# A change to a kernel

A Trainium2 kernel in raw Bass. Each change is traced through the code before it is run; then its result is given, and at the end why.

## The inputs

From the reference program:

~~~python
D_MODEL = 1024
BATCH = 1
SEQ = 256
DEPTH = 2
D_FF = 2816
D_MIX = D_MODEL
POOL_CH = D_MIX // 2
POOL_WINDOWS = (2, 4, 8, 16)
POOL_GROUPS = len(POOL_WINDOWS)
POOL_GC = POOL_CH // POOL_GROUPS
CONV_CH = D_MIX - POOL_CH
CONV_WIDTH = 31
AB_IN = POOL_CH + 2 * CONV_CH
SGU_CH = D_MIX
SGU_HEADS = 8
SGU_HC = SGU_CH // SGU_HEADS
CHUNK = 128
N_EVEN = (DEPTH + 1) // 2
N_ODD = DEPTH // 2
EPS = 1e-6
kernel_name = "hybrid_pool_conv_sgu_macaron"
_drawn_inputs = setup_inputs
def setup_inputs(seed: int = 0) -> dict:
    key = jax.random.key(seed)
    ks = iter(jax.random.split(key, 32))
    def nrm(shape, scale):
        return jax.random.normal(next(ks), shape, jnp.float32) * scale
    def gain(shape):
        return 1.0 + nrm(shape, 0.05)
    return {
        "x": nrm((BATCH, SEQ, D_MODEL), 1.0),
        "ffn1_norm": gain((DEPTH, D_MODEL)),
        "ffn1_w_in": nrm((DEPTH, D_MODEL, 2 * D_FF), D_MODEL ** -0.5),
        "ffn1_w_out": nrm((DEPTH, D_FF, D_MODEL), D_FF ** -0.5),
        "mix_norm": gain((DEPTH, D_MODEL)),
        "ffn2_norm": gain((DEPTH, D_MODEL)),
        "ffn2_w_in": nrm((DEPTH, D_MODEL, 2 * D_FF), D_MODEL ** -0.5),
        "ffn2_w_out": nrm((DEPTH, D_FF, D_MODEL), D_FF ** -0.5),
        "ab_w_in": nrm((N_EVEN, D_MODEL, AB_IN), D_MODEL ** -0.5),
        "pool_w": nrm((N_EVEN, POOL_GROUPS, POOL_GC, POOL_GC), POOL_GC ** -0.5),
        "pool_b": nrm((N_EVEN, POOL_GROUPS, POOL_GC), 0.02),
        "pool_scale": 0.5 + nrm((N_EVEN, POOL_CH), 0.05),
        "conv_w": nrm((N_EVEN, CONV_WIDTH, CONV_CH), CONV_WIDTH ** -0.5),
        "conv_b": nrm((N_EVEN, CONV_CH), 0.02),
        "conv_ln_g": gain((N_EVEN, CONV_CH)),
        "conv_ln_b": nrm((N_EVEN, CONV_CH), 0.02),
        "ab_w_out": nrm((N_EVEN, D_MIX, D_MODEL), D_MIX ** -0.5),
        "sgu_w_in": nrm((N_ODD, D_MODEL, 2 * SGU_CH), D_MODEL ** -0.5),
        "sgu_ln_g": gain((N_ODD, SGU_CH)),
        "sgu_ln_b": nrm((N_ODD, SGU_CH), 0.02),
        "sgu_w": nrm((N_ODD, SGU_HEADS, CHUNK, CHUNK), CHUNK ** -0.5),
        "sgu_b": 1.0 + nrm((N_ODD, SGU_HEADS, CHUNK), 0.05),
        "sgu_w_out": nrm((N_ODD, SGU_CH, D_MODEL), SGU_CH ** -0.5),
        "final_norm": gain((D_MODEL,)),
    }
def setup_inputs(seed=0):
    import zlib
    import numpy as np
    out = dict(_drawn_inputs(seed))
    spreads = {}
    factors = {'pool_b': 7.805,
     'conv_b': 3.172,
     'conv_ln_b': 6.462,
     'sgu_ln_g': 3.727,
     'sgu_ln_b': 8.0,
     'sgu_b': 3.485}
    for name, (base, spread) in spreads.items():
        noise = np.random.default_rng([zlib.crc32(name.encode()), seed]).standard_normal(out[name].shape)
        drawn = base * np.exp(spread * noise) if base else spread * noise
        out[name] = __import__('jax').numpy.asarray(drawn.astype(out[name].dtype))
    for name, factor in factors.items():
        out[name] = (out[name] * factor).astype(out[name].dtype)
    return out
~~~

## The kernel

This version passes the check below. Parts that the changes do not touch are left out, as marked.

~~~python
from contextlib import ExitStack
import concourse.bass as bass
from concourse import mybir
ALU = mybir.AluOpType
ACT = mybir.ActivationFunctionType
F32 = mybir.dt.float32
F32R = mybir.dt.float32r
I32 = mybir.dt.int32
# ... lines 9 to 15 stand in the diff
RAW = 3
RING = 6
def at(count, per, i):
    return count if i is None else i * per + count
def hybrid_trunk(nc, x, ffn1_norm, ffn1_w_in, ffn1_w_out, mix_norm, ffn2_norm, ffn2_w_in, ffn2_w_out,
                 ab_w_in, pool_w, pool_b, pool_scale, conv_w, conv_b, conv_ln_g, conv_ln_b, ab_w_out,
                 sgu_w_in, sgu_ln_g, sgu_ln_b, sgu_w, sgu_b, sgu_w_out, final_norm, out):
    _, T, D = x.shape
    TT = T // P
    KD = D // P
    FF = ffn1_w_out.shape[1]
# ... lines 27 to 29 left out
    TAPS = conv_w.shape[1]
    CT = CONV_CH // P
    G = len(POOL_WINDOWS)
    HEADS = sgu_w.shape[1]
    HALF = D // 2
# ... lines 35 to 37 left out
    stages = [("ffn", ffn1_w_in[0], ffn1_w_out[0], ffn1_norm[0]), ("mix0", None, None, mix_norm[0]),
              ("ffn", ffn2_w_in[0], ffn2_w_out[0], ffn2_norm[0]),
              ("ffn", ffn1_w_in[1], ffn1_w_out[1], ffn1_norm[1]), ("mix1", None, None, mix_norm[1]),
              ("ffn", ffn2_w_in[1], ffn2_w_out[1], ffn2_norm[1])]
    gains = [s[3] for s in stages] + [final_norm]
# ... lines 43 to 46 left out
    base, fill0, ffn0, unit0, gated0 = [0], [0], [0], [0], [0]
    for kind, *_ in stages:
        base.append(base[-1] + slabs_of[kind])
        fill0.append(fill0[-1] + banks_of[kind])
        ffn0.append(ffn0[-1] + (STEPS if kind == "ffn" else 0))
        unit0.append(unit0[-1] + units_of[kind])
        gated0.append(gated0[-1] + gated_of[kind])
# ... lines 54 to 60 stand in the diff
            order += ["taps", "columns"]
        if kind == "mix0":
            order += [("pooled", 0), ("pooled", 1), ("pool", 0), ("pool", 1), "var", "spread"]
        if kind == "mix1":
            order += [("spatial_w", 0), ("spatial_w", 1)] + [("spatial", j) for j in range(4)]
    small = {name: n for n, name in enumerate(order)}
    with ExitStack() as ctx:
        def sb(name, shape, dt=F32):
            return ctx.enter_context(nc.sbuf_tensor(name, shape, dt))
        def sem(name):
            return ctx.enter_context(nc.semaphore(name))
        raw = sb("raw", [P, RAW, SLAB])
        w_hi = sb("w_hi", [P, RING, SLAB], F32R)
        w_lo = sb("w_lo", [P, RING, SLAB], F32R)
        xres = sb("xres", [P, TT, D])
        xs = sb("xs", [P, TT, D])
        xn_hi = sb("xn_hi", [P, KD, T], F32R)
        xn_lo = sb("xn_lo", [P, KD, T], F32R)
        act_hi = sb("act_hi", [P, KD, T], F32R)
        act_lo = sb("act_lo", [P, KD, T], F32R)
        sgh = sb("sgh", [P, 2, 2, T])
        gain = sb("gain", [P, 2, D])
        scratch = sb("scratch", [P, 6144])
# ... lines 84 to 89 stand in the diff
        minus_half = sb("minus_half", [P, TT])
        cnt_i = sb("cnt_i", [P, 16], I32)
        share = sb("share", [P, G, 16])
        pool_bias = sb("pool_bias", [P, G])
        warm = sb("warm", [P, 1])
# ... lines 95 to 99 left out
        CONSTS = 11
        ga = ctx.enter_context(nc.psum_tensor("ga", [P, 2, T], F32))
        ub = ctx.enter_context(nc.psum_tensor("ub", [P, 2, T], F32))
        row = [b[:, :, :].rearrange("p a b -> p (a b)") for b in (ga, ub)]
        acc = [[ctx.enter_context(nc.psum_tensor(f"acc{t}{h}", [P, HALF], F32)) for h in range(2)]
               for t in range(TT)]
        tp = [ctx.enter_context(nc.psum_tensor(f"tp{b}", [P, 512], F32)) for b in range(2)]
# ... lines 107 to 122 left out
        y = xs[:, 0, :].rearrange("p (c t) -> p c t", c=CT)
        yc = xs[:, 1, :].rearrange("p (c t) -> p c t", c=CT)
        sq = sgh[:, :, :, :].rearrange("p a b t -> p (a b) t")
# ... lines 126 to 131 stand in the diff
        uT = scratch[:, 0:KD * T].rearrange("p (k t) -> p k t", k=KD)
        ln_g = scratch[:, 2048:2048 + D]
        ln_b = scratch[:, 3072:3072 + D]
# ... lines 135 to 148 stand in the diff
        first_out = sem("first_out")
        first_rows = sem("first_rows")
        gated = sem("gated")
        hidden_full = sem("hidden_full")
        ga_free = sem("ga_free")
        ub_free = sem("ub_free")
        h_hi_done = sem("h_hi_done")
        h_done = sem("h_done")
        consts = sem("consts")
# ... lines 158 to 160 left out
        x_ready = sem("x_ready")
        ms_ready = sem("ms_ready")
        eps_ready = sem("eps_ready")
        rstd_ready = sem("rstd_ready")
        xs_ready = sem("xs_ready")
        small_full = sem("small_full")
        small_free = sem("small_free")
        xn_hi_ready = sem("xn_hi_ready")
# ... lines 169 to 189 left out
        scaled = [sem(f"scaled{h}") for h in range(2)]
# ... lines 191 to 193 left out
        def _(sp):
            def load(n, dst, src, i=None):
                if n >= RAW or i is not None:
                    sp.wait_ge(lo_split, at(n - RAW + 1, RING, i))
                for a in range(2):
                    sp.dma_start(dst(raw[:, n % RAW, :])[a], src[a]).then_inc(raw_landed[n % RAW], 16)
# ... lines 200 to 203 left out
            def load_in(n, w, o, i=None):
                src = in_view(w)[:, :, o:o + WIDTH]
                load(n, lambda slab: whole(slab, WIDTH), (src[:, 0:KD // 2], src[:, KD // 2:]), i)
            def load_out(n, w, c, i=None):
                src = out_view(w)[:, c, :]
                load(n, lambda slab: whole(slab, D), (src[:, 0:1], src[:, 1:2]), i)
            def load_rows(n, w, half, o, i=None):
                src = in_view(w)[:, 4 * half:4 * half + 4]
                def columns(slab):
                    both = slab.rearrange("p (c n) -> p c n", n=WIDE)
# ... lines 214 to 221 stand in the diff
                    .then_inc(gain_landed[k % 2], 16)
            def in_view(w):
                return w.rearrange("(c p) n -> p c n", p=P)
            def out_view(w):
                return w.rearrange("(c p) n -> p c n", p=P)
            def pair(o, other, i=None):
# ... lines 228 to 244 stand in the diff
                            for a in range(2):
                                load_rows(n + a, w_in, a, pair(s * WIDTH, FF, i), run)
                            load_out(n + 2, w_out, bass.ds(i * 4 + 2 * (s - 1), 2), run)
                    turn(0, None)
                    if k == 0:
                        sp.dma_start(pw, pool_w[0].rearrange("g c d -> c g d")).then_inc(mix0_landed, 16)
                        sp.dma_start(tap_rows, conv_w[0]).then_inc(mix0_landed, 16)
# ... lines 252 to 255 left out
                        for r, src in enumerate(rows):
                            sp.dma_start(col_rows[r * CT:(r + 1) * CT, :], src).then_inc(mix0_landed, 16)
# ... lines 258 to 286 left out
                else:
# ... lines 288 to 292 left out
                    sp.wait_ge(slab_used, b)
# ... lines 294 to 298 left out
            for t in range(TT):
                for h in range(2):
                    sp.wait_ge(scaled[h], t + 1)
                    sp.dma_start(out[0, t * P:(t + 1) * P, h * HALF:(h + 1) * HALF],
                                 xs[:, t, h * HALF:(h + 1) * HALF]).then_inc(out_landed, 16)
# ... lines 304 to 320 stand in the diff
                for lo, hi in ((0, 2), (2, 3)):
                    part = window[:, :, lo:hi, :].rearrange("p g b t -> p g (b t)")
                    pool.affine_select(out=part, in_=part, compare_op=ALU.is_ge, fill=0.0, base=0,
                                       pattern=[[0, G], [1, (hi - lo) * P]], channel_multiplier=-1)\
# ... lines 325 to 341 left out
            def root(lo, hi):
# ... lines 343 to 345 left out
                pool.tensor_tensor(rstd[:, lo:hi], ms_eps[:, lo:hi], minus_half[:, lo:hi], ALU.pow)\
                    .then_inc(rstd_ready, 1)
            for k in range(len(stages) + 1):
# ... lines 349 to 352 left out
                kind = stages[k][0] if k < len(stages) else None
                if kind == "mix0":
                    root(0, TT)
                if kind == "mix1":
                    pool.wait_ge(spatial_landed, 16)
                    pool.affine_select(out=spatial_w, in_=spatial_w, compare_op=ALU.is_ge, fill=0.0, base=0,
                                       pattern=[[0, HEADS], [-1, P]], channel_multiplier=1)\
                        .then_inc(mask_ready, 1)
                    root(0, TT)
# ... lines 362 to 376 stand in the diff
                    split(nxt)
# ... lines 378 to 398 stand in the diff
                    act.wait_ge(x_ready, 4 * (last - 1) + 2 * t + h + 1)
                    c, o = slice(h * HALF, (h + 1) * HALF), (2 * t + h) * HALF
                    act.activation(scratch[:, o:o + HALF], xres[:, t, c], ACT.Square, scale=float(D) ** -0.5,
                                   accum_out=ms[:, t, h:h + 1]).then_inc(ms_ready, 1)
                act.wait_ge(gained, 2 * t + 2)
                act.wait_ge(rstd_ready, ROOTS - 1 + t)
                act.activation(xs[:, t, HALF:], xs[:, t, HALF:], ACT.Copy, scale=rstd[:, t:t + 1])\
                    .then_inc(scaled[1], 1)
            def gate(n, f, func, i=None, per=2):
                act.wait_ge(slab_used, at(n + 1, RING, i))
# ... lines 409 to 445 stand in the diff
                    n = b + 2 + 3 * (STEPS - 3)
# ... lines 447 to 454 stand in the diff
                        n += 2
                elif kind == "mix0":
                    gate_rows(0, b, r, f, ACT.Sigmoid)
# ... lines 458 to 460 left out
                    act.wait_ge(small_full, n + 1)
                    act.wait_ge(consts, CONSTS)
                    act.activation(conv_in[:, 0:2, LEAD:], tp[n % 2][:, :].rearrange("p (j t) -> p j t", j=2),
                                   ACT.Copy).then_inc(small_free, 1)
# ... lines 465 to 525 left out
                else:
# ... lines 527 to 537 left out
                    for j in range(4):
                        bank, free = ((ga, ga_free), (ub, ub_free))[j % 2]
                        act.wait_ge(slab_used, b + 5 + j)
                        act.activation(uT[:, 2 * j:2 * j + 2, :], bank[:, :, :], ACT.Gelu).then_inc(free, 1)
# ... lines 542 to 551 left out
        def _(dve):
            nxt = 0
            steps = 0
# ... lines 555 to 568 stand in the diff
                while nxt <= min(n, TOTAL - 1):
                    split(nxt)
                    nxt += 1
# ... lines 572 to 576 left out
            def root_wait(value):
                nonlocal roots
                roots += 1
# ... lines 580 to 599 stand in the diff
                                             in1=gain[:, k % 2, c], op0=ALU.mult, op1=ALU.mult)\
# ... lines 601 to 607 stand in the diff
                                      hi.bitcast(F32), ALU.subtract).then_inc(small_free, 1)
            def final(t):
                last = len(stages)
                if t == 0:
                    dve.wait_ge(first_out, last)
                for h in range(2):
                    if t == 1:
                        if h == 0:
                            dve.wait_ge(half_out, 1)
                        else:
                            dve.wait_ge(slab_used, base[last])
# ... lines 619 to 625 stand in the diff
                    dve.tensor_tensor(xs[:, t, c], xres[:, t, c], gain[:, last % 2, c], ALU.mult)\
                        .then_inc(gained, 1)
                dve.wait_ge(ms_ready, 4 * last + 2 * t + 2)
                root_wait(dve.tensor_scalar(ms_eps[:, t:t + 1], ms[:, t, 0:1], ms[:, t, 1:2], EPS,
                                            ALU.add, ALU.add))
# ... lines 631 to 646 stand in the diff
                                  tp[bank][:, :].rearrange("p (j t) -> p j t", j=2),
# ... lines 648 to 654 stand in the diff
                dve.wait_ge(share_done, G)
                dve.reciprocal(share[:, :, :], share[:, :, :]).then_inc(share_done, 1)
                dve.wait_ge(share_done, G + 1)
# ... lines 658 to 672 stand in the diff
                    with dve.Fori(0, (STEPS - 3) // 2) as i:
                        for j in range(2):
# ... lines 675 to 682 stand in the diff
                    if k == 0:
                        n = small["taps"]
                        dve.wait_ge(small_full, n + 1)
                        dve.tensor_copy(taps[:, :, :],
                                        tp[n % 2][:, 0:CT * TAPS].rearrange("p (c k) -> p c k", c=CT))\
                            .then_inc(small_free, 1)
                        n = small["columns"]
                        dve.wait_ge(small_full, n + 1)
                        dve.tensor_copy(cols[:, :, :], tp[n % 2][:, 0:5 * CT].rearrange("p (r c) -> p r c", c=CT))\
                            .then_inc(small_free, 1)
                        dve.wait_ge(small_free, n + 1)
                        dve.tensor_tensor(pool_bias[:, :], cols[:, 0, :], cols[:, 1, :], ALU.mult)\
                            .then_inc(cols_ready, 1)
                    n = b + 2 + 3 * (STEPS - 3)
# ... lines 697 to 704 stand in the diff
                        n += 2
                elif kind == "mix0":
                    product_rows(0, g, e)
# ... lines 708 to 711 left out
                    last = {}
# ... lines 713 to 824 left out
        def _(pe):
            def three(dst, s_hi, s_lo, m_hi, m_lo, start, stop):
                pe.matmul(dst, s_hi, m_hi, start=start, stop=False)
                pe.matmul(dst, s_hi, m_lo, start=False, stop=False)
                return pe.matmul(dst, s_lo, m_hi, start=False, stop=stop)
            def slab_ready(n, i=None):
                pe.wait_ge(lo_split, at(n + 1, RING, i))
            def slab_in(n, bank, between=None):
                for j in range(2):
                    if between is not None and j == 1:
                        between()
                    for c in range(KD):
                        o = c * WIDTH + j * P
                        mm = three(bank[:, j, :], w_hi[:, n % RING, o:o + P], w_lo[:, n % RING, o:o + P],
                                   xn_hi[:, c, :], xn_lo[:, c, :], c == 0, c == KD - 1)
                return mm
            def rows_in(n, t, half, fresh=None, between=None):
                tok = slice(t * P, (t + 1) * P)
# ... lines 843 to 850 stand in the diff
                    mm = three(row[t], xn_hi[:, c, tok], xn_lo[:, c, tok], w_hi[:, n % RING, o],
                               w_lo[:, n % RING, o], c == 0, c == KD - 1)
                return mm
            def slab_out(n, t, tile, start, stop, between=None, half=None, parts=(0, 1)):
                tok = slice(t * P, (t + 1) * P)
                for c in parts:
                    if between is not None and c == 1:
                        between()
                    for h in range(2):
                        o = slice(c * D + h * HALF, c * D + (h + 1) * HALF)
                        mm = three(acc[t][h][:, :], act_hi[:, tile + c, tok], act_lo[:, tile + c, tok],
                                   w_hi[:, n % RING, o], w_lo[:, n % RING, o], start and c == 0, stop and c == 1)
                        if half is not None and (c, h) == (1, 0):
                            mm.then_inc(half, 1)
                return mm
            def small_bank(name):
                n = small[name]
                if n >= 2:
                    pe.wait_ge(small_free, n - 1)
                return tp[n % 2]
# ... lines 871 to 904 stand in the diff
                    between()
                slab_ready(n + 1, i)
                rows_in(n + 1, 0, 1).then_inc(first_rows, 1)
                rows_in(n + 1, 1, 1).then_inc(slab_used, 1)
            def turned(bank):
                for j in range(2):
                    for t in range(TT):
                        o = j * T + t * P
                        mm = pe.transpose(bank[:, o:o + P], sgh[:, 1, t, j * P:(j + 1) * P], ident[:, :])
                mm.then_inc(hidden_full, 1)
            def hidden(k, f):
                bank = small_bank(("hidden", k))
                pe.wait_ge(ub_free, f + 1)
# ... lines 918 to 929 left out
            def tail(k, slabs, ready, start=None):
                for t in range(TT):
                    for a, (n, tile) in enumerate(slabs):
# ... lines 933 to 937 left out
                        if last and t == TT - 1:
                            if k + 1 < len(stages):
                                between = lambda: transposes(k + 1, 0)
                            else:
                                half = half_out
                        mm = slab_out(n, t, tile, start == n, last, between, half)
                        if t == TT - 1:
                            mm.then_inc(slab_used, 1)
                    if t == 0:
                        mm.then_inc(first_out, 1)
# ... lines 948 to 962 stand in the diff
                        for t in range(TT):
                            mm = slab_out(n, t, 2 * slot, start, False)
                        mm.then_inc(slab_used, 1)
# ... lines 966 to 1124 left out
~~~

## The check

Each version is built for the chip and then run in the instruction-level simulator with its race detector on. The run must end, and the outputs must be finite and agree with the reference within bounds. A version can fail by a data race, a semaphore race, a deadlock, NaN or inf, wrong values, a read of memory that it has not written, or a refusal by the build. The simulator fills memory that was never written with NaN and refuses most reads of bytes that still belong to an earlier tile.

## Change 1, to the kernel above

~~~diff
--- before.py
+++ after.py
@@ -9,7 +9,7 @@
 P = 128
 EPS = 1e-6
 POOL_WINDOWS = (2, 4, 8, 16)
-WARM_UP = 14
+WARM_UP = 4
 SLAB = 2048
 WIDTH = 256
 WIDE = 512
@@ -54,7 +54,8 @@
     TOTAL = base[-1]
     order = []
     for k, (kind, *_) in enumerate(stages):
-        order += [("norm", k, t, h) for t in range(TT) for h in range(2)]
+        order += [("norm", k, t, h) for t in range(TT) for h in range(2)] if k else \
+            [("norm", k, t, h) for h in range(2) for t in range(TT)]
         if kind == "mix0":
             order += [("hidden", k)]
         if k == 0:
@@ -84,6 +85,7 @@
         ident = sb("ident", [P, P])
         ones = sb("ones", [P, P])
         avg = sb("avg", [P, P])
+        gain_cols = sb("gain_cols", [P, KD])
         ms = sb("ms", [P, TT, 2])
         ms_eps = sb("ms_eps", [P, TT])
         rstd = sb("rstd", [P, TT])
@@ -126,6 +128,11 @@
         SHARED = 10
         pe_taps = [(CT - 1, q) for q in range(TAPS)] + [(CT - 2, q) for q in range(TAPS - SHARED, TAPS)]
         DIAGS = 2 * D // P
+        gain_rows = xs[0:KD, 1, HALF:HALF + P]
+        def chunks(t, h):
+            return 8 * h + 4 * t
+        def gain_count(k):
+            return 16 * (k // 2 + k % 2)
         def tap_diag(m):
             half, o = m % DIAGS // KD, m % KD * P
             return (xs if half == 0 else gain)[:, 1, o:o + P]
@@ -135,14 +142,20 @@
         sb_rep = scratch[:, 4096:4096 + HEADS * P].rearrange("p (h s) -> p h s", h=HEADS)
         spatial_wT = scratch[:, 5120:5120 + HEADS * P].rearrange("p (h s) -> p h s", h=HEADS)
         spatial_w = sgh[:, :, :, :].rearrange("p a b t -> p (a b t)").rearrange("p (h s) -> p h s", h=HEADS)
-        x_landed = [sem(f"x_landed{t}") for t in range(TT)]
+        x_landed = [[sem(f"x_landed{t}{h}") for h in range(2)] for t in range(TT)]
+        rows_landed = sem("rows_landed")
+        gain_turned = sem("gain_turned")
+        gain_cols_ready = sem("gain_cols_ready")
+        early_landed = [sem(f"early_landed{n}") for n in range(2)]
         gain_landed = [sem(f"gain_landed{i}") for i in range(2)]
         mix0_landed = sem("mix0_landed")
         mix1_landed = sem("mix1_landed")
         spatial_landed = sem("spatial_landed")
         raw_landed = [sem(f"raw_landed{i}") for i in range(RAW)]
-        hi_half = sem("hi_half")
-        lo_half = sem("lo_half")
+        hi_piece = sem("hi_piece")
+        lo_piece = sem("lo_piece")
+        first_hi = sem("first_hi")
+        first_lo = sem("first_lo")
         hi_split = sem("hi_split")
         lo_split = sem("lo_split")
         slab_used = sem("slab_used")
@@ -214,8 +227,8 @@
                     return both[:, :, 0:WIDTH], both[:, :, WIDTH:]
                 load(n, columns, [src[:, :, c] for c in o], i)
             def gain_load(k):
-                if k >= 2:
-                    sp.wait_ge(xs_ready, 4 * (k - 1))
+                if k >= 3:
+                    sp.wait_ge(xs_ready, 4 * (k - 2))
                 if k == 3:
                     sp.wait_ge(slab_used, base[2])
                 sp.dma_start(gain[:, k % 2, :], gains[k].rearrange("(a d) -> a d", a=1).broadcast_to([P, D]))\
@@ -228,17 +241,29 @@
                 if i is None:
                     return slice(o, o + WIDTH), slice(o + other, o + other + WIDTH)
                 return bass.ds(i * (2 * WIDTH) + o, WIDTH), bass.ds(i * (2 * WIDTH) + (o + other), WIDTH)
-            sp.dma_start(xres[:, 0, :], x[0, 0:P, :]).then_inc(x_landed[0], 16)
+            def load_x(t, h):
+                c = slice(h * HALF, (h + 1) * HALF)
+                sp.dma_start(xres[:, t, c], x[0, t * P:(t + 1) * P, c]).then_inc(x_landed[t][h], 16)
+            def load_quarters(n, w, half, o):
+                src = in_view(w)[:, 4 * half:4 * half + 4]
+                slab = raw[:, n, :].rearrange("p (c n) -> p c n", n=WIDE)
+                for a, landed in ((0, early_landed[n]), (2, raw_landed[n])):
+                    for j, c in enumerate(o):
+                        sp.dma_start(slab[:, a:a + 2, j * WIDTH:(j + 1) * WIDTH], src[:, a:a + 2, c])\
+                            .then_inc(landed, 16)
             for k, (kind, w_in, w_out, _) in enumerate(stages):
                 b = base[k]
                 if kind == "ffn":
                     if k == 0:
-                        gain_load(0)
-                    load_rows(b, w_in, 0, pair(0, FF))
-                    if k == 0:
-                        for t in range(1, TT):
-                            sp.dma_start(xres[:, t, :], x[0, t * P:(t + 1) * P, :]).then_inc(x_landed[t], 16)
-                    load_rows(b + 1, w_in, 1, pair(0, FF))
+                        load_x(0, 0)
+                        load_quarters(0, w_in, 0, pair(0, FF))
+                        load_x(1, 0)
+                        load_x(0, 1)
+                        load_x(1, 1)
+                        load_quarters(1, w_in, 1, pair(0, FF))
+                    else:
+                        load_rows(b, w_in, 0, pair(0, FF))
+                        load_rows(b + 1, w_in, 1, pair(0, FF))
                     def turn(i, run):
                         for j in range(2):
                             n, s = b + 2 + 3 * j, 1 + j
@@ -304,17 +329,17 @@
             sp.wait_ge(out_landed, 16 * 2 * TT)
         @block.gpsimd
         def _(pool):
-            pool.memset(minus_half[:, :], -0.5).then_inc(consts, 1)
-            pool.memset(ident[:, :], 0.0).then_inc(consts, 1)
             pool.memset(ones[:, :], 1.0).then_inc(consts, 1)
             pool.memset(avg[:, :], 1.0 / CONV_CH).then_inc(consts, 1)
+            pool.memset(ident[:, :], 0.0).then_inc(consts, 1)
+            pool.memset(minus_half[:, :], -0.5).then_inc(consts, 1)
+            pool.wait_ge(consts, 4)
+            pool.affine_select(out=ident[:, :], in_=ident[:, :], compare_op=ALU.not_equal, fill=1.0,
+                               base=0, pattern=[[-1, P]], channel_multiplier=1).then_inc(consts, 1)
             for g, w in enumerate(POOL_WINDOWS):
                 pool.memset(window[:, g, :, :], 1.0 / w).then_inc(consts, 1)
             pool.memset(conv_in[:, :, 0:LEAD], 0.0).then_inc(consts, 1)
             pool.iota(cnt_i[:, :], pattern=[[1, 16]], base=1, channel_multiplier=0).then_inc(consts, 1)
-            pool.wait_ge(consts, CONSTS - 1)
-            pool.affine_select(out=ident[:, :], in_=ident[:, :], compare_op=ALU.not_equal, fill=1.0,
-                               base=0, pattern=[[-1, P]], channel_multiplier=1).then_inc(consts, 1)
             def windows():
                 pool.wait_ge(share_done, G + 2)
                 n = 0
@@ -362,15 +387,14 @@
         @block.scalar
         def _(act):
             nxt = 0
+            act.dma_start(gain_rows, gains[0].rearrange("(c p) -> c p", p=P)).then_inc(rows_landed, 16)
+            act.wait_ge(consts, 4)
+            act.activation(warm[:, :], minus_half[:, 0:1], ACT.Silu)
             def split(n, i=None):
                 act.wait_ge(raw_landed[n % RAW], at(32 * (n // RAW + 1), 32 * RING // RAW, i))
                 if n >= RING:
                     act.wait_ge(slab_used, at(n - RING + 1, RING, i))
-                o = 0
-                if n == 0:
-                    o = SLAB // 2
-                    act.activation(w_hi[:, 0, 0:o], raw[:, 0, 0:o], ACT.Copy).then_inc(hi_half, 1)
-                act.activation(w_hi[:, n % RING, o:], raw[:, n % RAW, o:], ACT.Copy).then_inc(hi_split, 1)
+                act.activation(w_hi[:, n % RING, :], raw[:, n % RAW, :], ACT.Copy).then_inc(hi_split, 1)
             def split_to(n):
                 nonlocal nxt
                 while nxt <= min(n, TOTAL - 1):
@@ -378,21 +402,55 @@
                     nxt += 1
             def norm(k, t):
                 for h in range(2):
-                    if k == 0:
-                        act.wait_ge(x_landed[t], 16)
-                    else:
-                        act.wait_ge(x_ready, 4 * (k - 1) + 2 * t + h + 1)
+                    act.wait_ge(x_ready, 4 * (k - 1) + 2 * t + h + 1)
                     act.activation(xs[:, t, h * HALF:(h + 1) * HALF], xres[:, t, h * HALF:(h + 1) * HALF],
                                    ACT.Square, scale=float(D) ** -0.5,
                                    accum_out=ms[:, t, h:h + 1]).then_inc(ms_ready, 1)
-                if k == 0 and t == 1:
-                    split_to(1)
                 for h in range(2):
                     n = small[("norm", k, t, h)]
                     act.wait_ge(small_full, n + 1)
                     act.activation(xn_hi[:, 4 * h:4 * h + 4, t * P:(t + 1) * P],
                                    tp[n % 2][:, :].rearrange("p (c t) -> p c t", c=4), ACT.Copy)\
                         .then_inc(xn_hi_ready, 1)
+            def piece(n, lo, hi, landed):
+                act.wait_ge(landed, 32)
+                act.activation(w_hi[:, n, lo:hi], raw[:, n, lo:hi], ACT.Copy)\
+                    .then_inc(hi_split if hi == SLAB else hi_piece, 1)
+            def square(t, h):
+                act.wait_ge(x_landed[t][h], 16)
+                c = slice(h * HALF, (h + 1) * HALF)
+                act.activation(xs[:, t, c], xres[:, t, c], ACT.Square, scale=float(D) ** -0.5,
+                               accum_out=ms[:, t, h:h + 1]).then_inc(ms_ready, 1)
+            def chunk_hi(t, h, lo=0, hi=4):
+                n = small[("norm", 0, t, h)]
+                act.wait_ge(small_full, n + 1)
+                for a in range(lo, hi):
+                    c = 4 * h + a
+                    act.activation(xn_hi[:, c, t * P:(t + 1) * P], tp[n % 2][:, a * P:(a + 1) * P], ACT.Copy,
+                                   scale=gain_cols[:, c:c + 1]).then_inc(first_hi, 1)
+            def opening():
+                nonlocal nxt
+                square(0, 0)
+                act.wait_ge(gain_cols_ready, 1)
+                chunk_hi(0, 0, 0, 2)
+                piece(0, 0, 512, early_landed[0])
+                chunk_hi(0, 0, 2, 4)
+                piece(0, 512, 1024, early_landed[0])
+                piece(0, 1024, 1536, raw_landed[0])
+                piece(0, 1536, 2048, raw_landed[0])
+                square(1, 0)
+                chunk_hi(1, 0)
+                piece(1, 0, 1024, early_landed[1])
+                chunk_hi(0, 1)
+                piece(1, 1024, 2048, raw_landed[1])
+                chunk_hi(1, 1)
+                square(0, 1)
+                piece(2, 0, 1024, raw_landed[2])
+                gate_rows(0, 0, 0, 0, ACT.Silu, scaled=True)
+                piece(2, 1024, 2048, raw_landed[2])
+                square(1, 1)
+                gate_rows(1, 0, 0, 0, ACT.Silu, scaled=True)
+                nxt = 3
             def final(t):
                 last = len(stages)
                 for h in range(2):
@@ -409,37 +467,48 @@
                 if f:
                     act.wait_ge(ub_free, at(f, per, i))
                 act.activation(sgh[:, 0, :, :], ga[:, :, :], func).then_inc(ga_free, 1)
-            def gate_rows(t, n, r, f, func, i=None, per=2):
+            def gate_rows(t, n, r, f, func, i=None, per=2, scaled=False):
                 if t == 0:
                     act.wait_ge(first_rows, at(r + 1, per, i))
                 else:
                     act.wait_ge(slab_used, at(n + 2, RING, i))
                 if f:
                     act.wait_ge((ga_free, ub_free)[t], at(f, per, i))
-                act.activation(sgh[:, 0, t, :], row[t][:, 0:WIDTH], func).then_inc(gated, 1)
+                if scaled:
+                    if n == 0:
+                        act.wait_ge(rstd_ready, t + 1)
+                    act.activation(sgh[:, 0, t, :], row[t][:, 0:WIDTH], func, scale=rstd[:, t:t + 1])\
+                        .then_inc(gated, 1)
+                else:
+                    act.activation(sgh[:, 0, t, :], row[t][:, 0:WIDTH], func).then_inc(gated, 1)
             def hidden_hi(slot, bank, e, i=None):
                 act.wait_ge(hidden_full, at(e + 1, 2, i))
                 act.activation(act_hi[:, 2 * slot:2 * slot + 2, :], tp[bank][:, :].rearrange("p (j t) -> p j t", j=2),
                                ACT.Copy).then_inc(h_hi_done, 1)
             for k, (kind, *_) in enumerate(stages):
                 b, f = base[k], fill0[k]
-                norm(k, 0)
-                split_to(b)
-                norm(k, 1)
-                split_to(b + (2 if k == 0 else 1 if kind == "ffn" else 3))
+                if k == 0:
+                    opening()
+                else:
+                    norm(k, 0)
+                    split_to(b)
+                    norm(k, 1)
+                    split_to(b + (1 if kind == "ffn" else 3))
                 r, e = unit0[k], ffn0[k]
                 if kind == "ffn":
-                    gate_rows(0, b, r, f, ACT.Silu)
-                    split_to(b + 3)
-                    gate_rows(1, b, r, f, ACT.Silu)
+                    late = k == 0
+                    if k:
+                        gate_rows(0, b, r, f, ACT.Silu)
+                        split_to(b + 3)
+                        gate_rows(1, b, r, f, ACT.Silu)
                     split_to(b + 5)
                     with act.Fori(0, (STEPS - 3) // 2) as i:
                         for j in range(2):
                             n, s = b + 2 + 3 * j, 1 + j
                             hidden_hi(j, j, e + j, i)
                             split(n + 4, i)
-                            gate_rows(0, n, r + s, f + s, ACT.Silu, i)
-                            gate_rows(1, n, r + s, f + s, ACT.Silu, i)
+                            gate_rows(0, n, r + s, f + s, ACT.Silu, i, scaled=late)
+                            gate_rows(1, n, r + s, f + s, ACT.Silu, i, scaled=late)
                             split(n + 5, i)
                             split(n + 6, i)
                     nxt += 3 * (STEPS - 3)
@@ -447,8 +516,8 @@
                     for s in (STEPS - 2, STEPS - 1):
                         hidden_hi((s - 1) % 2, (s - 1) % 2, e + s - 1)
                         split_to(n + 5)
-                        gate_rows(0, n, r + s, f + s, ACT.Silu)
-                        gate_rows(1, n, r + s, f + s, ACT.Silu)
+                        gate_rows(0, n, r + s, f + s, ACT.Silu, scaled=late)
+                        gate_rows(1, n, r + s, f + s, ACT.Silu, scaled=late)
                         if s == STEPS - 1:
                             hidden_hi(2, 0, e + s)
                         split_to(n + 7)
@@ -555,14 +624,8 @@
             roots = 0
             tsplit = []
             def split(n, i=None):
-                o = 0
-                if n == 0:
-                    o = SLAB // 2
-                    dve.wait_ge(hi_half, 1)
-                    dve.tensor_tensor(w_lo[:, 0, 0:o], raw[:, 0, 0:o], w_hi[:, 0, 0:o].bitcast(F32),
-                                      ALU.subtract).then_inc(lo_half, 1)
                 dve.wait_ge(hi_split, at(n + 1, RING, i))
-                dve.tensor_tensor(w_lo[:, n % RING, o:], raw[:, n % RAW, o:], w_hi[:, n % RING, o:].bitcast(F32),
+                dve.tensor_tensor(w_lo[:, n % RING, :], raw[:, n % RAW, :], w_hi[:, n % RING, :].bitcast(F32),
                                   ALU.subtract).then_inc(lo_split, 1)
             def split_to(n):
                 nonlocal nxt
@@ -580,20 +643,19 @@
                 value.then_inc(eps_ready, 1)
                 dve.wait_ge(rstd_ready, roots)
             def norm(k, t):
-                if k:
-                    scale = 0.5 if stages[k - 1][0] == "ffn" else 1.0
-                    if t == 0:
-                        dve.wait_ge(first_out, k)
-                    else:
-                        dve.wait_ge(slab_used, base[k])
-                    for h in range(2):
-                        xh = xres[:, t, h * HALF:(h + 1) * HALF]
-                        dve.scalar_tensor_tensor(out=xh, in0=acc[t][h][:, :], scalar=scale, in1=xh,
-                                                 op0=ALU.mult, op1=ALU.add).then_inc(x_ready, 1)
+                scale = 0.5 if stages[k - 1][0] == "ffn" else 1.0
+                if t == 0:
+                    dve.wait_ge(first_out, k)
+                else:
+                    dve.wait_ge(slab_used, base[k])
+                for h in range(2):
+                    xh = xres[:, t, h * HALF:(h + 1) * HALF]
+                    dve.scalar_tensor_tensor(out=xh, in0=acc[t][h][:, :], scalar=scale, in1=xh,
+                                             op0=ALU.mult, op1=ALU.add).then_inc(x_ready, 1)
                 dve.wait_ge(ms_ready, 4 * k + 2 * t + 2)
                 root_wait(dve.tensor_scalar(ms_eps[:, t:t + 1], ms[:, t, 0:1], ms[:, t, 1:2], EPS,
                                             ALU.add, ALU.add))
-                dve.wait_ge(gain_landed[k % 2], 16 * (k // 2 + 1))
+                dve.wait_ge(gain_landed[k % 2], gain_count(k))
                 for h in range(2):
                     c = slice(h * HALF, (h + 1) * HALF)
                     dve.scalar_tensor_tensor(out=xs[:, t, c], in0=xres[:, t, c], scalar=rstd[:, t:t + 1],
@@ -601,7 +663,7 @@
                         .then_inc(xs_ready, 1)
                 for h in range(2):
                     n = small[("norm", k, t, h)]
-                    dve.wait_ge(xn_hi_ready, 4 * k + 2 * t + h + 1)
+                    dve.wait_ge(xn_hi_ready, 4 * (k - 1) + 2 * t + h + 1)
                     hi = xn_hi[:, 4 * h:4 * h + 4, t * P:(t + 1) * P]
                     dve.tensor_tensor(xn_lo[:, 4 * h:4 * h + 4, t * P:(t + 1) * P],
                                       tp[n % 2][:, :].rearrange("p (c t) -> p c t", c=4),
@@ -619,7 +681,7 @@
                     xh = xres[:, t, h * HALF:(h + 1) * HALF]
                     dve.scalar_tensor_tensor(out=xh, in0=acc[t][h][:, :], scalar=0.5, in1=xh,
                                              op0=ALU.mult, op1=ALU.add).then_inc(x_ready, 1)
-                dve.wait_ge(gain_landed[last % 2], 16 * (last // 2 + 1))
+                dve.wait_ge(gain_landed[last % 2], gain_count(last))
                 for h in range(2):
                     dve.wait_ge(x_ready, 4 * (last - 1) + 2 * t + h + 1)
                     c = slice(h * HALF, (h + 1) * HALF)
@@ -631,16 +693,69 @@
                 dve.wait_ge(gained, 2 * t + 1)
                 dve.tensor_scalar(xs[:, t, 0:HALF], xs[:, t, 0:HALF], rstd[:, t:t + 1], None, ALU.mult)\
                     .then_inc(scaled[0], 1)
+            def piece(n, lo, hi, count):
+                if hi == SLAB:
+                    dve.wait_ge(hi_split, count)
+                else:
+                    dve.wait_ge(hi_piece, count)
+                dve.tensor_tensor(w_lo[:, n, lo:hi], raw[:, n, lo:hi], w_hi[:, n, lo:hi].bitcast(F32),
+                                  ALU.subtract).then_inc(lo_split if hi == SLAB else lo_piece, 1)
+            def chunk_lo(t, h, lo=0, hi=4):
+                n = small[("norm", 0, t, h)]
+                for a in range(lo, hi):
+                    c = 4 * h + a
+                    dve.wait_ge(first_hi, chunks(t, h) + a + 1)
+                    dve.scalar_tensor_tensor(out=xn_lo[:, c, t * P:(t + 1) * P], in0=tp[n % 2][:, a * P:(a + 1) * P],
+                                             scalar=gain_cols[:, c:c + 1],
+                                             in1=xn_hi[:, c, t * P:(t + 1) * P].bitcast(F32),
+                                             op0=ALU.mult, op1=ALU.subtract)\
+                        .then_inc(small_free if a == 3 else first_lo, 1)
+            def mean_eps(t, squares):
+                nonlocal roots
+                roots += 1
+                dve.wait_ge(ms_ready, squares)
+                dve.tensor_scalar(ms_eps[:, t:t + 1], ms[:, t, 0:1], ms[:, t, 1:2], EPS, ALU.add, ALU.add)\
+                    .then_inc(eps_ready, 1)
+            def opening():
+                nonlocal nxt
+                dve.wait_ge(gain_turned, 1)
+                dve.tensor_copy(gain_cols[:, :], acc[0][0][:, 0:KD]).then_inc(gain_cols_ready, 1)
+                dve.wait_ge(gain_cols_ready, 1)
+                chunk_lo(0, 0, 0, 2)
+                piece(0, 0, 512, 1)
+                chunk_lo(0, 0, 2, 4)
+                piece(0, 512, 1024, 2)
+                piece(0, 1024, 1536, 3)
+                piece(0, 1536, 2048, 1)
+                chunk_lo(1, 0)
+                piece(1, 0, 1024, 4)
+                chunk_lo(0, 1)
+                piece(1, 1024, 2048, 2)
+                chunk_lo(1, 1)
+                mean_eps(0, 3)
+                piece(2, 0, 1024, 5)
+                product_rows(0, 0, scaled=True)
+                piece(2, 1024, 2048, 3)
+                mean_eps(1, 4)
+                product_rows(1, 0, scaled=True)
+                nxt = 3
             def product(n, f, out):
                 dve.wait_ge(slab_used, n + 1)
                 dve.wait_ge(ga_free, f + 1)
                 dve.tensor_tensor(out, ub[:, :, :], sgh[:, 0, :, :], ALU.mult).then_inc(ub_free, 1)
-            def product_rows(t, g, e=0, i=None):
+            def product_rows(t, g, e=0, i=None, scaled=False):
                 if e and t == 0:
                     dve.wait_ge(hidden_full, at(e, 2, i))
                 dve.wait_ge(gated, at(g + t + 1, 4, i))
-                dve.tensor_tensor(sgh[:, 1, t, :], row[t][:, WIDTH:WIDE], sgh[:, 0, t, :], ALU.mult)\
-                    .then_inc((ga_free, ub_free)[t], 1)
+                if scaled:
+                    if g == 0:
+                        dve.wait_ge(rstd_ready, t + 1)
+                    dve.scalar_tensor_tensor(out=sgh[:, 1, t, :], in0=row[t][:, WIDTH:WIDE],
+                                             scalar=rstd[:, t:t + 1], in1=sgh[:, 0, t, :], op0=ALU.mult,
+                                             op1=ALU.mult).then_inc((ga_free, ub_free)[t], 1)
+                else:
+                    dve.tensor_tensor(sgh[:, 1, t, :], row[t][:, WIDTH:WIDE], sgh[:, 0, t, :], ALU.mult)\
+                        .then_inc((ga_free, ub_free)[t], 1)
             def hidden_lo(slot, bank, e, i=None):
                 dve.wait_ge(h_hi_done, at(e + 1, 2, i))
                 dve.tensor_tensor(act_lo[:, 2 * slot:2 * slot + 2, :],
@@ -648,7 +763,7 @@
                                   act_hi[:, 2 * slot:2 * slot + 2, :].bitcast(F32), ALU.subtract)\
                     .then_inc(h_done, 1)
             def shares():
-                dve.wait_ge(consts, CONSTS - 1)
+                dve.wait_ge(consts, CONSTS)
                 for g, w in enumerate(POOL_WINDOWS):
                     dve.tensor_scalar(share[:, g, :], cnt_i[:, :], float(w), None, ALU.min)\
                         .then_inc(share_done, 1)
@@ -658,15 +773,20 @@
                 dve.tensor_copy(window[:, :, 0, 0:16], share[:, :, :]).then_inc(share_done, 1)
             for k, (kind, *_) in enumerate(stages):
                 b, f, e = base[k], fill0[k], ffn0[k]
-                norm(k, 0)
-                split_to(b)
-                norm(k, 1)
-                split_to(b + (2 if k == 0 else 1 if kind == "ffn" else 3))
+                if k == 0:
+                    opening()
+                else:
+                    norm(k, 0)
+                    split_to(b)
+                    norm(k, 1)
+                    split_to(b + (1 if kind == "ffn" else 3))
                 g = gated0[k]
                 if kind == "ffn":
-                    product_rows(0, g, e)
-                    split_to(b + 3)
-                    product_rows(1, g)
+                    late = k == 0
+                    if k:
+                        product_rows(0, g, e)
+                        split_to(b + 3)
+                        product_rows(1, g)
                     split_to(b + 5)
                     if k == 0:
                         shares()
@@ -675,8 +795,8 @@
                             n, s = b + 2 + 3 * j, 1 + j
                             hidden_lo(j, j, e + j, i)
                             split(n + 4, i)
-                            product_rows(0, g + 2 * s, e + s, i)
-                            product_rows(1, g + 2 * s, e + s, i)
+                            product_rows(0, g + 2 * s, e + s, i, late)
+                            product_rows(1, g + 2 * s, e + s, i, late)
                             split(n + 5, i)
                             split(n + 6, i)
                     nxt += 3 * (STEPS - 3)
@@ -697,8 +817,8 @@
                     for s in (STEPS - 2, STEPS - 1):
                         hidden_lo((s - 1) % 2, (s - 1) % 2, e + s - 1)
                         split_to(n + 5)
-                        product_rows(0, g + 2 * s, e + s)
-                        product_rows(1, g + 2 * s)
+                        product_rows(0, g + 2 * s, e + s, scaled=late)
+                        product_rows(1, g + 2 * s, scaled=late)
                         if s == STEPS - 1:
                             hidden_lo(2, 0, e + s)
                         split_to(n + 7)
@@ -843,8 +963,6 @@
                 if fresh is not None:
                     pe.wait_ge(small_free, fresh + half + 1)
                 for a in range(4):
-                    if n == 0 and t == 0 and a == 2:
-                        slab_ready(0)
                     if between is not None and a in between:
                         between[a]()
                     c, o = 4 * half + a, slice(a * WIDE, (a + 1) * WIDE)
@@ -871,34 +989,59 @@
             def transposes(k, t, halves=(0, 1)):
                 for h in halves:
                     bank = small_bank(("norm", k, t, h))
-                    pe.wait_ge(xs_ready, 4 * k + 2 * t + h + 1)
+                    if k:
+                        pe.wait_ge(xs_ready, 4 * (k - 1) + 2 * t + h + 1)
+                    else:
+                        pe.wait_ge(x_landed[t][h], 16)
                     for c in range(4):
                         o = h * HALF + c * P
-                        mm = pe.transpose(bank[:, c * P:(c + 1) * P], xs[:, t, o:o + P], ident[:, :])
+                        mm = pe.transpose(bank[:, c * P:(c + 1) * P], (xs if k else xres)[:, t, o:o + P],
+                                          ident[:, :])
                     mm.then_inc(small_full, 1)
             def first_unit(k, f):
                 b = base[k]
                 fresh = [small[("norm", k, t, 0)] for t in range(TT)]
                 late = {2: lambda: transposes(k, 1, (0,)), 3: lambda: transposes(k, 1, (1,))}
-                if f:
-                    pe.wait_ge(ga_free, f)
-                if b:
-                    slab_ready(b)
+                pe.wait_ge(ga_free, f)
+                slab_ready(b)
+                rows_in(b, 0, 0, fresh[0])
+                slab_ready(b + 1)
+                rows_in(b + 1, 0, 1, fresh[0], late).then_inc(first_rows, 1)
+                pe.wait_ge(ub_free, f)
+                rows_in(b, 1, 0, fresh[1]).then_inc(slab_used, 1)
+                rows_in(b + 1, 1, 1, fresh[1]).then_inc(slab_used, 1)
+            def chunk_rows(n, t, half, between):
+                tok = slice(t * P, (t + 1) * P)
+                for a in range(4):
+                    if a in between:
+                        between[a]()
+                    if a < 3:
+                        pe.wait_ge(first_lo, 3 * (2 * half + t) + a + 1)
+                    else:
+                        pe.wait_ge(small_free, small[("norm", 0, t, half)] + 1)
+                    if t == 0 and n == 0 and a < 3:
+                        pe.wait_ge(lo_piece, a + 1)
+                    elif t == 0 and n == 1 and a == 0:
+                        pe.wait_ge(lo_piece, 4)
+                    elif t == 0 and a >= 2:
+                        slab_ready(n)
+                    c, o = 4 * half + a, slice(a * WIDE, (a + 1) * WIDE)
+                    mm = three(row[t], xn_hi[:, c, tok], xn_lo[:, c, tok], w_hi[:, n, o], w_lo[:, n, o],
+                               c == 0, c == KD - 1)
+                return mm
+            def opening_unit():
+                chunk_rows(0, 0, 0, {2: lambda: transposes(0, 1, (0,))})
+                chunk_rows(0, 1, 0, {2: lambda: transposes(0, 0, (1,)), 3: lambda: transposes(0, 1, (1,))})\
+                    .then_inc(slab_used, 1)
+                chunk_rows(1, 0, 1, {}).then_inc(first_rows, 1)
+                chunk_rows(1, 1, 1, {}).then_inc(slab_used, 1)
+            def unit(n, f, i=None, between=None):
+                if n == 2 and i is None:
+                    pe.wait_ge(lo_piece, 5)
                 else:
-                    pe.wait_ge(lo_half, 1)
-                rows_in(b, 0, 0, fresh[0], late if k == 0 else None)
-                if k == 0:
-                    rows_in(b, 1, 0, fresh[1]).then_inc(slab_used, 1)
-                slab_ready(b + 1)
-                rows_in(b + 1, 0, 1, fresh[0], None if k == 0 else late).then_inc(first_rows, 1)
-                if k:
-                    pe.wait_ge(ub_free, f)
-                    rows_in(b, 1, 0, fresh[1]).then_inc(slab_used, 1)
-                rows_in(b + 1, 1, 1, fresh[1]).then_inc(slab_used, 1)
-            def unit(n, f, i=None, between=None):
-                slab_ready(n, i)
+                    slab_ready(n, i)
                 pe.wait_ge(ga_free, at(f, 2, i))
-                rows_in(n, 0, 0)
+                rows_in(n, 0, 0, between={2: lambda: slab_ready(2)} if n == 2 and i is None else None)
                 pe.wait_ge(ub_free, at(f, 2, i))
                 rows_in(n, 1, 0).then_inc(slab_used, 1)
                 if between is not None:
@@ -948,15 +1091,21 @@
             def warm_up(count):
                 for _ in range(count):
                     pe.matmul(ga[:, 0, 0:P], ones[:, :], avg[:, :], start=True, stop=True)
-            pe.wait_ge(consts, 4)
-            warm_up(WARM_UP)
-            pe.wait_ge(consts, CONSTS)
-            transposes(0, 0)
+            pe.wait_ge(consts, 2)
+            warm_up(3)
+            pe.wait_ge(consts, 5)
+            pe.wait_ge(rows_landed, 16)
+            pe.transpose(acc[0][0][:, 0:KD], gain_rows, ident[0:KD, 0:KD]).then_inc(gain_turned, 1)
+            warm_up(1)
+            transposes(0, 0, (0,))
             warm_up(WARM_UP)
             for k, (kind, *_) in enumerate(stages):
                 b, f, e = base[k], fill0[k], ffn0[k]
                 if kind == "ffn":
-                    first_unit(k, f)
+                    if k == 0:
+                        opening_unit()
+                    else:
+                        first_unit(k, f)
                     def step_out(n, slot, done, start, i=None):
                         slab_ready(n, i)
                         pe.wait_ge(h_done, at(done, 2, i))
~~~

### Trace

1. Hunks in order.
 - `WARM_UP` goes from 14 to 4.
 - The `order` list for k=0 puts h outermost.
 - `gain_cols` is new, [128, 8] fp32.
 - `gain_rows` aliases `xs[0:8, 1, 512:640]`; `chunks` and `gain_count` are new.
 - Semaphores: `x_landed` is per half; `rows_landed`, `gain_turned`, `gain_cols_ready`, `early_landed`, the piece counters, `first_hi` and `first_lo` appear.
 - SP: the `gain_load` threshold changes; `load_x` and `load_quarters` replace the opening loads.
 - Pool: const order changes.
 - Act and DVE: `opening()`, and the `scaled` gate and product.
 - DVE: `xn_hi_ready` and gain counts are rebased.
 - PE: `transposes` reads `xres` at k=0; `chunk_rows`, `opening_unit` and a new preamble.

2. Consts. Pool now issues ones, avg, ident zero, minus_half (4), the select (5), four windows (9), conv_in (10) and iota (11). This equals `CONSTS = 11`. PE waits 2 and reads ones and avg; Act waits 4 and reads minus_half; PE waits 5 before using `ident`. The select waits for 4. `shares()` waits for 11, which covers iota. All increments come from one Pool queue, which the Trainium skill's PSUM page calls strict FIFO.

3. Is the gain transpose legal and ordered? Act's DMA fills 8 rows of 128; PE waits `rows_landed` 16. The [8,128] input with `ident[0:8,0:8]` gives [128,8] in `acc[0][0][:, 0:8]`. DVE waits `gain_turned`, copies, and waits its own `gain_cols_ready`; Act waits it too. `square(1, 1)` later overwrites the `gain_rows` bytes, but Act is already past `gain_cols_ready`, which follows the PE read. The next writer of `acc[0][0]` is the output matmul behind `h_done`, a DVE increment after the copy. Closed.

4. DMA counts. `load_quarters(0)` puts 2×16 on `early_landed[0]` and 2×16 on `raw_landed[0]`; `piece` waits 32 on each. Later `split(3)` waits 32·(1+1)=64 on `raw_landed[0]`, that is 32 plus the ordinary 32. Quarter a=0 covers rows 0 and 1, bytes of columns 0 to 1024 of the slab, which matches the pieces. Slab 2 arrives by the ordinary `load` with 32. Slot 0 is reloaded after `lo_split` 1, given by the last piece of slab 0, after its earlier pieces on DVE.

5. Piece counters. Act's `hi_piece` runs 1, 2, 3 (slab 0), 4 (slab 1), 5 (slab 2); `hi_split` takes 1, 2, 3 from the pieces that end at SLAB. DVE waits 1, 2, 3, then `hi_split` 1, then 4, 2, 5, 3. These agree. PE for slab 0, t=0 waits `lo_piece` 1, 2, 3 for a=0..2 and `slab_ready(0)` for a=3. Slab 1 waits `lo_piece` 4 at a=0 and `slab_ready(1)` at a=2. An unlooped unit 2 waits 5 and then `slab_ready(2)` at a=2; a looped one takes the full wait. Both are covered.

6. Small banks. The new order numbers (0,0)=0, (1,0)=1, (0,1)=2, (1,1)=3 for (t,h). PE transposes in that order: the preamble, `chunk_rows(0,0,0)` at a=2, then `chunk_rows(0,1,0)` at a=2 and a=3. Number 2 waits `small_free` 1 and number 3 waits 2. `chunk_lo` gives one `small_free` per chunk set and three `first_lo`; PE's `3 * (2 * half + t) + a + 1` runs 1 to 12. `chunks` gives bases 0, 4, 8, 12 for `first_hi`, matching Act's order.

7. Does any opening wait form a cycle? Act reaches `gate_rows(0)` needing `first_rows` 1 and `rstd_ready` 1. All four chunk sets and slab 1 precede it on Act and DVE, so PE can finish `chunk_rows(1,0,1)`. `mean_eps(0, 3)` needs squares (0,0), (1,0), (0,1), all earlier on Act. DVE then needs `gated` 1 and `hi_split` 3; Act gives both before `square(1, 1)`, the fourth square, which frees `mean_eps(1, 4)`. `gate_rows(1)` needs `slab_used` 2, given by PE's two t=1 calls. No cycle appears. Pool's lines 343 to 345 and 349 to 352 are left out, but DVE still supplies two eps increments in t order.

8. Values. `gain_cols` multiplies feature partitions of the transposed x, and `rstd` multiplies token partitions of `row[t]`. Silu receives rstd times the gate, and the product multiplies the up half by rstd, so the algebra is kept. The loops and tail all pass `late` at k=0, in DVE's loop positionally `(t, g, e, i, late)`. The next write of `rstd` needs an eps that DVE issues after stage 0's products and after Act's stage 1 squares, so no reader is overtaken.

9. k=0 no longer increments `xs_ready` or `xn_hi_ready`; the printed waits in `transposes` and DVE's `norm` use 4·(k−1). `gain_load(3)` waits 4, the norm of k=1. Slot 0 now first holds k=2, so it needs no wait. `gain_count` gives 16, 16, 32, 32, 48, 48 for k=1..6, matching three loads per slot. Waits in left-out mixer lines cannot be checked.

10. `xres`. Its k=0 readers are the four squares and the four PE transposes. DVE's write at k=1 waits `first_out`, later on PE than every transpose, and DVE has already waited for four squares. All four x halves are waited for by PE.

11. Operands. `chunk_lo` has one PSUM tensor, an SBUF scalar and an SBUF tensor, all starting at partition 0. Act's Copy with a pointer scale already occurs in `final`. PSUM outputs are fp32. `gain_cols` adds 32 bytes per partition; the printed large tensors sum to 204 KiB, but some allocations are left out, so no total can be formed. Semaphores grow by nine; the total is not printed.

12. Do Act and DVE read one PSUM bank together? `chunk_hi` for a=1 may run while `chunk_lo` for a=0 reads other columns of the same tp bank: `first_hi` orders each chunk only against its own residual. Earlier, `xn_hi_ready` made DVE wait for Act's whole-bank read. The Trainium skill's PSUM page says that such a pair of reads collides on the chip, disjoint columns included. The check, however, is a simulated race detector; no printed line shows that it counts two reads as a conflict. The bytes are only read, and PE refills the bank after `small_free`. This stays open as a hazard.

13. Forecast. No certain fault follows from the printed lines; counters, values and buffer reuse agree. The riskiest new access is the overlapped tp read of step 12; against data corruption through reuse it is closed by PE's `small_free` waits in `small_bank` and `chunk_rows`, not against a read-read bank check. Should it fail, a bank conflict is the likeliest cause, followed by an unseen stale counter wait. A pass is the more likely result.

Verdict before the run: it passes the check (chance of passing: 68 in 100).

### Result

The version failed with a data race.

~~~text
PsumBankConflict: PSUM bank conflict (core 0): DVE READ(tp0) and the earlier Activation READ(tp0) both use PSUM bank 6, partitions 0-31, and nothing orders them: the earlier instruction is Activation instruction #8 and engine DVE is only synchronized with Activation instructions through #4.
Prior Instruction I-795 : ACT Activation out=[dt.float32r@xn_hi_set+768:[[2048, 128], [1, 128]]] in=[dt.float32@tp0_set+384:[[512, 128], [1, 128]], 0, dt.float32@gain_cols_set+3:[[8, 128], [1, 1]], 0] func=ActivationFunctionType.Copy  update:S[first_hi]++1
Current Instruction I-1640 : DVE TensorScalarPtr wait:S[first_hi]>=1 out=[dt.float32r@xn_lo_set:[[2048, 128], [1, 128]]] in=[dt.float32@tp0_set:[[512, 128], [1, 128]], dt.float32@gain_cols_set:[[8, 128], [1, 1]], dt.float32@xn_hi_set:[[2048, 128], [1, 128]]] op0=AluOpType.mult reverse0=False op1=AluOpType.subtract reverse1=False apply_transpose=False is_tensor_scalar_addr=False is_scalar_tensor_tensor=True is_tensor_tensor_scan=False negate_second_output=False  update:S[first_lo]++1
~~~

## Trying a fix

Step 12 found this: in tp0, DVE's a=0 residual waits only `first_hi` 1 while Act's a=3 read (`tp0_set+384`, instruction #8) is unordered. `chunk_lo` must wait for all four reads of its bank, `chunks(t, h) + 4`; Act's order stays untouched.

~~~diff
--- before.py
+++ after.py
@@ -705,5 +705,5 @@
                 for a in range(lo, hi):
                     c = 4 * h + a
-                    dve.wait_ge(first_hi, chunks(t, h) + a + 1)
+                    dve.wait_ge(first_hi, chunks(t, h) + 4)
                     dve.scalar_tensor_tensor(out=xn_lo[:, c, t * P:(t + 1) * P], in0=tp[n % 2][:, a * P:(a + 1) * P],
                                              scalar=gain_cols[:, c:c + 1],
~~~

Act's four reads of each tp bank now precede every DVE read of it, in all four chunk sets, and PE refills after `small_free`. Between Act's first and last chunk of (0, 0) stands only `piece(0, 0, 512)`, which waits for a DMA, so no cycle arises. The gain transpose, `ga` and `ub` reads look ordered. A second fault in left-out lines, such as an unseen rebased counter, remains the main risk. Chance of passing: 82 in 100.

The patched version passed the check.

The run confirms the forecast: with `chunks(t, h) + 4` the check passes, though the patched version was not run on a chip. The patch cures the fault, since DVE now starts on a bank only after Act's four reads of it. It gives up the chunk-by-chunk overlap of Act's and DVE's reads of one bank: DVE's first two residuals also wait behind `piece(0, 0, 512, early_landed[0])` on Act.

## Why change 1 failed

The Trainium skill's PSUM page decides it: two engines must be ordered per bank and quadrant, reads against reads included, at disjoint columns too. Before the change, one Act read of the whole bank raised `xn_hi_ready`, and DVE waited for it. On a chip overlapping reads do harm: the page measures ScalarE against VectorE reads raising PSUM_COLLISION, with readers mostly getting wrong data.

The trace in hindsight. Step 12 found the right engines, bank and missing order, and quoted the rule for reads at disjoint columns. It left the hazard open but discounted it with "no printed line shows that it counts two reads as a conflict". The check's text does not define a data race, so that line is true as far as it goes, but it gave no ground for discounting the hazard: the page's rule counts reads against reads, and the message shows that the check does too.

The printed code also showed the protection being removed: `dve.wait_ge(xn_hi_ready, 4 * k + 2 * t + h + 1)` covered the whole bank, and `first_hi` replaced it with a quarter-bank handshake.

Step 12 named only a=1 against a=0; Act's a=2 and a=3 are unordered against it as well. Step 6 called the same counters matching, which they are, but they order DVE's chunk a only after Act's chunks 0 to a, not against Act's later ones. For the same reason step 12's "only against its own residual" is too narrow: an Act read is also ordered before the later residuals of its bank. Step 13 named a bank conflict as the likeliest failure, yet its "No certain fault" is false: the missing order stands on every schedule. Step 5's piece counts hold, and the patched version keeps them.

To carry over. When a handshake between two of TensorE, ScalarE and VectorE over a PSUM tile is split into column chunks, check that every access of one engine to a bank and 32-partition quadrant is ordered against every access of the other to the same bank and quadrant, reads included. Distinct columns do not separate them.
